# A change to a kernel

A Trainium2 kernel in raw Bass for eight cores. Each change is traced through the code before it is run; then its result is given, and at the end why.

## The inputs

From the reference program:

~~~python
D_MODEL = 1024
BATCH = 1
SEQ = 1024
DEPTH = 1
N_HEADS_A = 16
N_KV_A = 2
HEAD_DIM_A = 64
GROUP_A = N_HEADS_A // N_KV_A
CMP_BLOCK = 32
CMP_STRIDE = 16
CMP_HIDDEN = 128
SEL_BLOCK = 64
SEL_TOPK = 16
WINDOW = 512
Q_BLOCK = 128
N_HEADS_R = 4
KEY_DIM_R = 128
VAL_DIM_R = 256
RET_CHUNK = 128
D_FF = ((8 * D_MODEL + 767) // 768) * 256
ROPE_THETA = 10000.0
EPS = 1e-6
NEG = -1e30
BIG = 1e9
W_Q_A = N_HEADS_A * HEAD_DIM_A
W_KV_A = 3 * 2 * N_KV_A * HEAD_DIM_A
W_G_A = 3 * N_HEADS_A
W_Q_R = N_HEADS_R * KEY_DIM_R
W_K_R = N_HEADS_R * KEY_DIM_R
W_V_R = N_HEADS_R * VAL_DIM_R
W_G_R = N_HEADS_R * VAL_DIM_R
W_MERGE = 2 * D_MODEL
IN_WIDTHS = (W_Q_A, W_KV_A, W_G_A, W_Q_R, W_K_R, W_V_R, W_G_R, W_MERGE)
IN_SPLITS = tuple(int(v) for v in np.cumsum(IN_WIDTHS)[:-1])
N_IN = sum(IN_WIDTHS)
kernel_name = "nsa_retention_gated_hybrid_block"
_drawn_inputs = setup_inputs
def setup_inputs(seed: int = 0) -> dict:
    key = jax.random.key(seed)
    ks = jax.random.split(key, 20)
    f32 = jnp.float32
    L = DEPTH
    nrm = lambda k, shape, s: jax.random.normal(k, shape, f32) * s
    gain = lambda k: 1.0 + 0.1 * jax.random.normal(k, (L, D_MODEL), f32)
    cmp_in = CMP_BLOCK * HEAD_DIM_A
    return {
        "x": jax.random.normal(ks[0], (BATCH, SEQ, D_MODEL), f32),
        "g_pre_mix": gain(ks[1]),
        "w_in": nrm(ks[2], (L, D_MODEL, N_IN), D_MODEL ** -0.5),
        "cmp_pos_k": nrm(ks[3], (L, CMP_BLOCK, HEAD_DIM_A), 0.1),
        "cmp_w1_k": nrm(ks[4], (L, cmp_in, CMP_HIDDEN), cmp_in ** -0.5),
        "cmp_w2_k": nrm(ks[5], (L, CMP_HIDDEN, HEAD_DIM_A), CMP_HIDDEN ** -0.5),
        "cmp_pos_v": nrm(ks[6], (L, CMP_BLOCK, HEAD_DIM_A), 0.1),
        "cmp_w1_v": nrm(ks[7], (L, cmp_in, CMP_HIDDEN), cmp_in ** -0.5),
        "cmp_w2_v": nrm(ks[8], (L, CMP_HIDDEN, HEAD_DIM_A), CMP_HIDDEN ** -0.5),
        "w_branch_a": nrm(ks[9], (L, N_HEADS_A * HEAD_DIM_A, D_MODEL), (N_HEADS_A * HEAD_DIM_A) ** -0.5),
        "w_branch_b": nrm(ks[10], (L, N_HEADS_R * VAL_DIM_R, D_MODEL), (N_HEADS_R * VAL_DIM_R) ** -0.5),
        "w_out": nrm(ks[11], (L, D_MODEL, D_MODEL), D_MODEL ** -0.5),
        "g_post_mix": gain(ks[12]),
        "g_pre_ffn": gain(ks[13]),
        "w_ffn_gate": nrm(ks[14], (L, D_MODEL, D_FF), D_MODEL ** -0.5),
        "w_ffn_up": nrm(ks[15], (L, D_MODEL, D_FF), D_MODEL ** -0.5),
        "w_ffn_down": nrm(ks[16], (L, D_FF, D_MODEL), D_FF ** -0.5),
        "g_post_ffn": gain(ks[17]),
    }
def setup_inputs(seed=0):
    import zlib
    import numpy as np
    out = dict(_drawn_inputs(seed))
    spreads = {}
    factors = {'cmp_pos_k': 8.0}
    for name, (base, spread) in spreads.items():
        noise = np.random.default_rng([zlib.crc32(name.encode()), seed]).standard_normal(out[name].shape)
        drawn = base * np.exp(spread * noise) if base else spread * noise
        out[name] = __import__('jax').numpy.asarray(drawn.astype(out[name].dtype))
    for name, factor in factors.items():
        out[name] = (out[name] * factor).astype(out[name].dtype)
    return out
~~~

## The kernel

This version passes the check below. Parts that the changes do not touch are left out, as marked.

~~~python
from contextlib import ExitStack
import concourse.bass as bass
from concourse import mybir
F32 = mybir.dt.float32
FR = mybir.dt.float32r
ALU = mybir.AluOpType
ACT = mybir.ActivationFunctionType
AX = mybir.AxisListType
P = 128
CORES = 8
S = 1024
D = 1024
KC = D // P
CH = S // P
# ... lines 15 to 18 left out
DH = 64
# ... lines 20 to 26 left out
FCH = FF // 256
# ... lines 28 to 30 left out
BLOCK = 2048
B_KV, B_KR, B_KW, B_QA, B_GATE, B_QR, B_VR, B_FILL = 0, 2, 4, 5, 9, 10, 12, 16
FILLERS = ("gate",) * 2 + ("merge",) * 4 + ("b",) * 2
N_FILL, FIRST_B = len(FILLERS), FILLERS.index("b")
B_WA = B_FILL + 2 * N_FILL
B_WO, B_FFN = B_WA + 4, B_WA + 8
# ... lines 37 to 39 left out
NB = B_FFN + 3 * FCH
B_W1 = NB
ATT_SPLITS = range(B_FILL + 4, B_WA + 3)
POOL_SPLITS = [B_QA + 2, B_FILL + 1, B_FILL + 2, B_FILL + 3, *ATT_SPLITS, B_FFN + 2, *DOWN[:-3]]
WHOLE = (B_WO, B_WO + 1)
BLOCK_WIDTH = {b: KC * 48 if b == B_GATE else BLOCK for b in range(NB)}
DVE_HI = list(ATT_SPLITS)[1::2]
JOIN = {B_WO: 6, B_WO + 1: 7, B_WO + 2: 8}
SLOT, _round = list(range(6)), [0, 1, 2, 3]
for _b in range(6, NB):
    SLOT.append(JOIN[_b] if _b in JOIN else _round.pop(0))
    _round.append(SLOT[-1])
SLOT_USE = [SLOT[:b + 1].count(SLOT[b]) for b in range(NB)]
# ... lines 53 to 56 left out
C_ID = 48
C_MASK = C_ID + P
N_MASK = 2 * P + DH
C_W2K, C_W2V = C_MASK + N_MASK, C_MASK + N_MASK + P
# ... lines 61 to 63 left out
N_CONST = C_DEC + RH * P
def layer(nc, xt_d, x_d, w_d, const_d, rope_d, pad_d, gain_d, out_d):
    with ExitStack() as ctx:
        def sem(name):
            return ctx.enter_context(nc.semaphore(name))
        def tile(scope, name, shape, dt=F32):
            return scope.enter_context(nc.sbuf_tensor(name, [P, *shape], dt))
# ... lines 71 to 77 left out
        const = tile(ctx, "const_table", [N_CONST])
# ... lines 79 to 85 left out
        ident = const[:, C_ID:C_ID + P]
# ... lines 87 to 116 left out
        w1 = [tile(sc2a, f"cmp_w1_{c}", [BLOCK]) for c in "kv"]
# ... lines 118 to 121 left out
        kk = tile(sc2, "sel_k_hi_twice", [KV, S], FR)
        kkw = tile(sc2, "win_cmp_k_hi_twice", [KV, NWIN * P + DH], FR)
        klo = tile(sc2, "sel_k_lo_pad", [KV, S], FR)
        klw = tile(sc2, "win_cmp_k_lo_pad", [KV, NWIN * P + DH], FR)
        kch, kcl = kkw[:, :, NWIN * P:], klw[:, :, NWIN * P:]
        maskr = tile(sc2, "masks_r", [N_MASK], FR)
        identr = tile(sc2, "ident_r", [P], FR)
        gates = tile(sc2, "gates", [3 * HEADS])
        sc2b = ExitStack()
        kcs = tile(sc2b, "cmp_in_k", [KV, 16 * CPITCH])
        vcs = tile(sc2b, "cmp_in_v", [KV, 16 * CPITCH])
        qrow = tile(sc2b, "q_rows", [D])
        qt = tile(sc2b, "q_rope_part", [HALF])
        qrr = tile(sc2b, "ret_q_rows", [RH * P])
        GH = tile(sc2b, "ret_state_pre_hi", [KC, P], FR)
        GL = tile(sc2b, "ret_state_pre_lo", [KC, P], FR)
        vo = tile(sc2b, "ret_v_own", [2, DV])
        Rf = tile(sc2b, "ret_state", [2, DV])
        im = tile(sc2b, "ret_inner", [RH * P])
        qdT = tile(sc2b, "ret_q_T", [RH * P])
        kT = tile(sc2b, "ret_k_T", [RH * P])
        hb = tile(sc2b, "cmp_bias", [2])
        hid = tile(sc2b, "cmp_hidden", [2, KV * NCMP])
        sc2b.close()
        sc3 = ExitStack()
        q2 = tile(sc3, "q_hi_lo", [HEADS, P], FR)
        q1 = tile(sc3, "q_hi_one", [4, P], FR)
        Pw = tile(sc3, "probs_win_cmp", [3, NWIN * P + DH])
        Ps = tile(sc3, "probs_sel", [3, S])
        pth.append(tile(sc3, "probs_T_hi_odd", [2, HALF], FR))
        ptl = [tile(sc3, f"probs_T_lo_{i}", [2, HALF], FR) for i in ("even", "odd")]
        nm, ls, li = (tile(sc3, n, [2, 3]) for n in ("neg_max", "row_sum", "row_sum_inv"))
        rg = tile(sc3, "row_weight", [4, 3])
        ya, yb, yT = (tile(sc3, n, [P]) for n in ("att_y_near", "att_y_far", "att_y_T"))
        sc3.close()
        sc2.close()
        scv.close()
        sco = ExitStack()
        vS = tile(sco, "sel_v_hi_lo", [CH, KV, P], FR)
        vW = tile(sco, "win_v_hi_lo", [NWIN, KV, P], FR)
        vC = tile(sco, "cmp_v_hi_lo", [KV, P], FR)
        sco.close()
        scb.close()
        scg = ExitStack()
        glog = tile(scg, "ret_gate", [D])
        scg.close()
        sc4 = ExitStack()
        turned = [(tile(sc4, f"rows_T_hi{i}", [KC, P], FR), tile(sc4, f"rows_T_lo{i}", [KC, P], FR)) for i in range(2)]
        slots += weight_slots(sc4, "late", 1)
        gain = tile(sc4, "gain_rows", [3, D])
        mixT = tile(sc4, "mix_T", [4, P])
        tile(sc4, "left_free", [256])
        tile(sc4, "gates_and_branches_in_place", [4 * D])
        slots += weight_slots(sc4, "last", 2)
# ... lines 176 to 192 left out
        w1_loaded = [sem("cmp_w1_k_loaded"), sem("cmp_w1_v_loaded")]
        block_hi, block_hi_dve = sem("block_hi"), sem("block_hi_dve")
        block_lo, block_lo_pool = sem("block_lo"), sem("block_lo_pool")
        multiplied = sem("blocks_multiplied")
# ... lines 197 to 207 left out
        def n_mult(b):
            return b - 4
        def load_sp(sp, b):
            before = earlier(b)
            if before is not None and before < 5:
                sp.wait_ge(*((kv_done, CH) if before < B_KR else (kr_done, CH)))
            elif before is not None:
                sp.wait_ge(multiplied, n_mult(before))
            if b == B_WO:
                sp.wait_ge(multiplied, n_mult(B_FILL + 2 * FIRST_B - 1))
            elif b in JOIN:
                sp.wait_ge(att_s, 2 * HEADS)
            sp.dma_start(raw_of(b), w_d[b, :, 0:BLOCK_WIDTH[b]]).then_inc(raw_loaded[SLOT[b]], 16)
        def split_act(act, b):
            act.wait_ge(raw_loaded[SLOT[b]], 16 * SLOT_USE[b])
            nc.scalar.activation(split_of(b)[0], raw_of(b), ACT.Copy).then_inc(block_hi, 1)
        def half_split_act(act, b, half):
# ... lines 225 to 227 left out
            done = nc.scalar.activation(split_of(b)[0][:, at], raw_of(b)[:, at], ACT.Copy)
# ... lines 229 to 233 left out
        def wait_hi(engine, b):
            if b in DVE_HI:
                engine.wait_ge(block_hi_dve, DVE_HI.index(b) + 1)
            else:
                engine.wait_ge(block_hi, sum(e not in DVE_HI and e not in WHOLE for e in range(b + 1)))
# ... lines 239 to 255 left out
        def split_dve(dve, b):
            wait_hi(dve, b)
            hi, lo = split_of(b)
            nc.vector.tensor_tensor(lo, raw_of(b), hi.bitcast(F32), ALU.subtract).then_inc(block_lo, 1)
# ... lines 260 to 263 left out
        def project_pe(pe, out, xh, xl, b, n, per, k0=0, k1=KC, wait=True, count=True):
            for k in range(k0, k1):
# ... lines 266 to 273 left out
                if count and r == per - 1:
                    mm.then_inc(multiplied, 1)
# ... lines 276 to 325 left out
        def x_hi_act(act, c, first=False):
# ... lines 327 to 332 left out
            nc.scalar.activation(x_of(c)[0][:, k], xt[:, c % 2, k], ACT.Copy).then_inc(x_hi, 1)
# ... lines 334 to 341 left out
        def keys_hi_act(act, c):
# ... lines 343 to 345 left out
            nc.scalar.activation(kph[:, c % 2, :], key_rows(c), ACT.Copy).then_inc(kp_hi, 1)
        def rows_hi_act(act, c):
            if c >= 1:
                act.wait_ge(g_done, KC * c)
            nc.scalar.activation(xsh[:], xr[:, c % 2, :], ACT.Copy).then_inc(xs_hi, 1)
        def stage1_act(act):
# ... lines 352 to 355 left out
            nc.scalar.activation(split_of(0)[0][:, 0:BLOCK // 2], raw_of(0)[:, 0:BLOCK // 2], ACT.Copy).then_inc(first_hi, 1)
            x_hi_act(act, 0)
            act.wait_ge(raw_loaded[0], 16)
            nc.scalar.activation(split_of(0)[0][:, BLOCK // 2:], raw_of(0)[:, BLOCK // 2:], ACT.Copy).then_inc(block_hi, 1)
            for b in (1, 2, 3):
                split_act(act, b)
# ... lines 362 to 364 left out
            for c in range(CH):
# ... lines 366 to 370 left out
                for dst, at in ((vs, 2 * P), (vcr, 3 * P), (rows, 0)):
                    w = 2 * P if dst is rows else P
                    done = nc.scalar.activation(dst[:, c, :], ps[:, c % 2, at:at + w], ACT.Copy, scale=rstd[:, c:c + 1])
# ... lines 374 to 382 left out
                for h in range(RH):
                    at = slice(h * P, (h + 1) * P)
                    nc.scalar.activation(key_rows(c)[:, at], ps[:, 3 + c % 2, at], ACT.Copy,
                                         scale=kscale[:, c, h:h + 1]).then_inc(kr_out, 1)
                if c >= WIN0:
                    act.wait_ge(kw_done, c - WIN0 + 1)
                    nc.scalar.activation(wrows[:, :, c - WIN0, :], ps[:, 2, 0:2 * P].rearrange("p (a n) -> p a n", a=2), ACT.Copy,
# ... lines 390 to 396 left out
                if c in (1, 3):
                    split_act(act, B_KW if c == 1 else B_QA)
# ... lines 399 to 407 left out
        def x_scale_dve(dve, c):
# ... lines 409 to 412 left out
            decay = const[:, C_DK + RH * c:C_DK + RH * (c + 1)]
# ... lines 414 to 419 left out
        def state_dve(dve, c):
            for f in range(KC):
                i = KC * c + f
                dve.wait_ge(g_done, i + 1)
                g = const[:, C_GT + f:C_GT + f + 1]
# ... lines 425 to 436 left out
        def stage1_dve(dve):
# ... lines 438 to 446 left out
            for b in (1, 2, 3):
                split_dve(dve, b)
# ... lines 449 to 451 left out
            for c in range(CH):
# ... lines 453 to 466 left out
                if c in (1, 3):
                    split_dve(dve, B_KW if c == 1 else B_QA)
# ... lines 469 to 485 left out
        def x_gain_pool(pool, c, first=False):
# ... lines 487 to 491 left out
            g = const[:, C_GT + k.start:C_GT + k.stop].unsqueeze(2).to_broadcast([P, k.stop - k.start, P])
# ... lines 493 to 513 left out
        def stage1_sp(sp):
            def x_turned(c, k, loaded):
                sp.dma_start(xt[:, c % 2, k], xt_d[c, :, k.start * P:k.stop * P].rearrange("p (k n) -> p k n", n=P)).then_inc(loaded, 16)
            def x_rows(c):
                sp.dma_start(xr[:, c % 2, :], x_d[c * P:(c + 1) * P, :]).then_inc(xr_loaded[c % 2], 16)
            sp.dma_start(const[:, 0:C_ID], const_d[:, 0:C_ID]).then_inc(gains_loaded, 16)
            x_turned(0, x_part(0, True), x_first_loaded)
            sp.dma_start(raw_of(0)[:, 0:BLOCK // 2], w_d[0, :, 0:BLOCK // 2]).then_inc(first_loaded, 16)
            x_turned(0, x_part(0, False), xt_loaded[0])
            sp.dma_start(raw_of(0)[:, BLOCK // 2:], w_d[0, :, BLOCK // 2:]).then_inc(raw_loaded[0], 16)
            for b in (1, 2, 3):
                load_sp(sp, b)
            x_turned(1, x_part(1, False), xt_loaded[1])
            x_rows(0)
            sp.dma_start(rope[:], rope_d).then_inc(rope_loaded, 16)
            x_rows(1)
            sp.dma_start(const[:, C_ID:], const_d[:, C_ID:]).then_inc(consts_loaded, 16)
            for c in range(2, CH):
                sp.wait_ge(x_lo, x_n(c - 2))
                x_turned(c, x_part(c, False), xt_loaded[c % 2])
                sp.wait_ge(xs_lo, c - 1)
                x_rows(c)
                if c == 2:
                    load_sp(sp, 4)
                    load_sp(sp, 5)
        qa_out, gate_out, qr_out = sem("q_out"), sem("gate_out"), sem("ret_q_out")
        q_roped, qr_roped = sem("q_roped"), sem("ret_q_roped")
        t_done, t_act, t_dve = sem("turned"), sem("turned_act"), sem("turned_dve")
        pads_set, c2_set = sem("pads_set"), sem("stage2_consts_set")
        gs_hi, gs_lo = sem("ret_pre_hi"), sem("ret_pre_lo")
        cmp_pos, cmp_hb, cmp_hid, cmp_kv, cmp_out, cmp_lo = (
            sem("cmp_positions"), sem("cmp_bias"), sem("cmp_hidden"), sem("cmp_kv"), sem("cmp_kv_out"), sem("cmp_k_lo"))
# ... lines 546 to 555 left out
        def turn_pe(pe, i, sources):
# ... lines 557 to 561 left out
            for j, src in enumerate(sources):
                mm = nc.tensor.transpose(ps[:, t_bank(i), j * P:(j + 1) * P], src, ident)
# ... lines 564 to 566 left out
        def values_pe(pe, h):
# ... lines 568 to 574 left out
            project_pe(pe, ps[:, vr_bank(h), 0:DV], XH, XL, B_VR + h, DV, 8, count=False)
        def state_values_pe(pe, h):
            pe.wait_ge(gs_lo, h + 1)
            project_pe(pe, ps[:, vr_bank(h), DV:2 * DV], GH, GL, B_VR + h, DV, 8, wait=False)
        def hidden_of(t):
            return ps[:, t, 0:KV * (NCMP + 2)].rearrange("p (v n) -> p v n", v=KV)
        def mlp_pe(pe, t):
            pe.wait_ge(qa_out, t + 1)
            pe.wait_ge(w1_loaded[t], 16)
# ... lines 584 to 586 left out
            src = (kcs, vcs)[t]
            for j in range(16):
                at = 2 * j % 16 * CPITCH + j // 8
                mm = nc.tensor.matmul(hidden_of(t), w1[t][:, j * P:(j + 1) * P], src[:, :, at:at + NCMP + 2],
# ... lines 591 to 610 left out
        Q_BANKS, CMP_BANK = (2, 0), 1
        def turn_q_pe(pe, g):
            pe.wait_ge(q_roped, g + 1)
            pe.wait_ge(*((gate_out, 1) if g == 0 else (cmp_hid, 1)))
            for j in range(4):
                mm = nc.tensor.transpose(ps[:, Q_BANKS[g], j * P:(j + 1) * P],
                                         qrow[:, (4 * g + j) * P:(4 * g + j + 1) * P], ident)
            mm.then_inc(tq_done, 1)
        def stage2_pe(pe):
# ... lines 620 to 623 left out
            for g in range(2):
                pe.wait_ge(kv_out, OWN + g)
                project_pe(pe, ps[:, g, :], XH, XL, B_QA + 2 * g, HALF, 4)
# ... lines 627 to 656 left out
            nc.tensor.matmul(ps[:, CMP_BANK, 0:KV * NCMP], const[:, C_W2K:C_W2K + P], hid[:, 0, :], start=True, stop=True)
            for v in range(KV):
                mm = nc.tensor.matmul(ps[0:NCMP, CMP_BANK, 256 + v * DH:256 + (v + 1) * DH],
                                      hid[:, 1, v * NCMP:(v + 1) * NCMP], const[:, C_W2V:C_W2V + DH], start=True, stop=True)
# ... lines 661 to 673 left out
        def turned_keys_act(act, i):
            hi, _, at, w = turned_keys(i)
            act.wait_ge(t_done, i + 1)
            for v in range(KV):
                half = slice(64 * v, 64 * v + 64)
                done = nc.scalar.activation(hi[half, v, at], ps[half, t_bank(i), 0:w], ACT.Copy)
# ... lines 680 to 694 left out
        def turned_cmp_act(act, i):
            act.wait_ge(t_done, i + 1)
            nc.scalar.activation(turned_cmp(i)[:, 0], by_offset(i, slice(0, 64)), ACT.Copy).then_inc(t_act, 1)
# ... lines 698 to 700 left out
        def state_split_act(act, h):
            if h >= 1:
                act.wait_ge(multiplied, n_mult(B_VR + h - 1))
            else:
                act.wait_ge(g_added, KC * OWN)
            nc.scalar.activation(GH[:], G[:, :, h * P:(h + 1) * P], ACT.Copy).then_inc(gs_hi, 1)
# ... lines 707 to 709 left out
        def value_out_act(act, h):
            act.wait_ge(multiplied, n_mult(B_VR + h))
            if h >= 2:
                act.wait_ge(o_done, h - 1)
            nc.scalar.activation(vo[:, h % 2, :], ps[:, vr_bank(h), 0:DV], ACT.Copy, scale=rs_own).then_inc(vo_out, 1)
# ... lines 715 to 717 left out
        def hidden_act(act, t):
            act.wait_ge(cmp_mlp, t + 1)
            nc.scalar.activation(hb[:, t:t + 1], hidden_of(t)[:, 0, NCMP + 1:NCMP + 2], ACT.Copy).then_inc(cmp_hb, 1)
# ... lines 721 to 723 left out
        def o_out_act(act, h):
            act.wait_ge(o_done, h + 1)
            nc.scalar.activation(ret[:, h, :], ps[:, O_BANKS[h], 0:DV], ACT.Copy).then_inc(o_out, 1)
        def stage2_act(act):
            for b in range(B_QA + 1, B_GATE + 1):
                split_act(act, b)
# ... lines 730 to 732 left out
            act.wait_ge(multiplied, n_mult(B_QA + 1))
            act.wait_ge(aq_scale, 1)
            nc.scalar.activation(qrow[:, 0:HALF], ps[:, 0, :], ACT.Copy, scale=aqscale[:]).then_inc(qa_out, 1)
            split_act(act, B_QR)
            act.wait_ge(multiplied, n_mult(B_QA + 3))
            nc.scalar.activation(qrow[:, HALF:D], ps[:, 1, :], ACT.Copy, scale=aqscale[:]).then_inc(qa_out, 1)
            split_act(act, B_QR + 1)
# ... lines 740 to 742 left out
            split_act(act, B_VR)
            act.wait_ge(multiplied, n_mult(B_GATE))
            nc.scalar.activation(gates[:], ps[:, 2, 0:48], ACT.Copy, scale=rs_own).then_inc(gate_out, 1)
            state_split_act(act, 0)
            act.wait_ge(multiplied, n_mult(B_QR + 1))
            act.wait_ge(q_scale, 1)
            for h in range(RH):
                at = slice(h * P, (h + 1) * P)
                nc.scalar.activation(qrr[:, at], ps[:, 3, at], ACT.Copy, scale=qscale[:, h:h + 1]).then_inc(qr_out, 1)
            split_act(act, B_VR + 1)
            turned_keys_act(act, T_KW0)
            turned_keys_act(act, T_KW1)
            act.wait_ge(t_done, T_K + 1)
            nc.scalar.activation(kT[:, 0:256], ps[:, t_bank(T_K), 0:256], ACT.Copy).then_inc(t_act, 1)
            value_out_act(act, 0)
            state_split_act(act, 1)
            split_act(act, B_VR + 2)
            value_out_act(act, 1)
            state_split_act(act, 2)
            hidden_act(act, 0)
            act.wait_ge(t_done, T_Q + 1)
            nc.scalar.activation(qdT[:, 0:256], ps[:, t_bank(T_Q), 0:256], ACT.Copy).then_inc(t_act, 1)
            turned_q_act(act, 0)
            split_act(act, B_VR + 3)
# ... lines 767 to 775 stand in the diff
            nc.scalar.activation(kch[:, :, 0:NCMP], ps[:, CMP_BANK, 0:KV * NCMP].rearrange("p (v n) -> p v n", v=KV), ACT.Copy)\
                .then_inc(cmp_out, 1)
            nc.scalar.activation(vC[0:NCMP, :, 0:DH], ps[0:NCMP, CMP_BANK, 256:256 + P].rearrange("p (v n) -> p v n", v=KV),
                                 ACT.Copy).then_inc(cmp_out, 1)
            o_out_act(act, 0)
            o_out_act(act, 1)
            split_act(act, B_FILL + 2)
            value_out_act(act, 3)
            exp_act(act, 0, 0)
            exp_act(act, 0, 1)
            o_out_act(act, 2)
            split_act(act, B_FILL + 3)
            exp_act(act, 1, 0)
            o_out_act(act, 3)
            exp_act(act, 1, 1)
        def turned_q_act(act, g):
            act.wait_ge(tq_done, g + 1)
# ... lines 793 to 802 stand in the diff
                src = ps[64 * a:64 * a + 64, Q_BANKS[g], :].rearrange("p (h n) -> p h n", h=4)
                done = nc.vector.tensor_tensor(q2[64:128, 8 * g + a:8 * g + 8:2, :], src,
                                               q2[0:64, 8 * g + a:8 * g + 8:2, :].bitcast(F32), ALU.subtract)
            done.then_inc(q_lo, 1)
        def stats_dve(dve, h):
            dve.wait_ge(o_out, h + 1)
            nc.vector.bn_stats(bst[:, h, :], ret[:, h, :]).then_inc(bn, 1)
        def stage2_dve(dve):
            split_dve(dve, B_QA + 1)
            split_dve(dve, B_QA + 3)
            split_dve(dve, B_GATE)
            turned_keys_dve(dve, T_KS0)
            turned_cmp_dve(dve, T_KC0)
            turned_cmp_dve(dve, T_VC0)
            for t, x in enumerate((kcs, vcs)):
                pos = const[:, C_POS + 16 * t:C_POS + 16 * (t + 1)].rearrange("p (n r) -> p r n", n=2)
                for v in range(KV):
                    spare = x[0:64, v, :].rearrange("p (r e n) -> p r e n", e=2, n=CPITCH)[:, :, :, NCMP + 1:]
                    for e in range(2):
                        done = nc.vector.tensor_copy(spare[:, :, e, :], pos[64 * e:64 * e + 64])
                done.then_inc(cmp_pos, 1)
            split_dve(dve, B_QR)
            split_dve(dve, B_QR + 1)
# ... lines 826 to 834 stand in the diff
            turned_keys_dve(dve, T_KW1)
            dve.wait_ge(t_act, T_K + 1)
            nc.vector.tensor_copy(kT[:, 256:512], ps[:, t_bank(T_K), 256:512]).then_inc(t_dve, 1)
            state_out_dve(dve, 0)
            state_split_dve(dve, 1)
            split_dve(dve, B_VR + 2)
            for t in (klo, klw):
                nc.vector.memset(t[64:128].bitcast(F32), 0.0).then_inc(pads_set, 1)
            state_out_dve(dve, 1)
            state_split_dve(dve, 2)
            dve.wait_ge(t_act, T_Q + 1)
            nc.vector.tensor_copy(qdT[:, 256:512], ps[:, t_bank(T_Q), 256:512]).then_inc(t_dve, 1)
            turned_q_dve(dve, 0)
# ... lines 848 to 869 stand in the diff
            nc.vector.reciprocal(gates[:], gates[:]).then_inc(g_inv, 1)
            dve.wait_ge(g_inv, 1)
            nc.vector.tensor_scalar(gates[:, 0:48:3], gates[:, 0:48:3], const[:, C_VALID:C_VALID + 1], None, ALU.mult)\
                .then_inc(g_ok, 1)
            dve.wait_ge(g_ok, 1)
            dve.wait_ge(cmp_out, 2)
            dve.wait_ge(pads_set, 3)
            nc.vector.tensor_tensor(kcl[0:64, :, 0:NCMP], ps[0:64, CMP_BANK, 0:KV * NCMP].rearrange("p (v n) -> p v n", v=KV),
# ... lines 878 to 884 stand in the diff
            weights_dve(dve, 0, 0)
            weights_dve(dve, 0, 1)
            max_dve(dve, 1, 0)
            max_dve(dve, 1, 1)
            weights_dve(dve, 1, 0)
            weights_dve(dve, 1, 1)
        def norm_stats_dve(dve):
            dve.wait_ge(bn, RH)
            for h in range(RH):
                nc.vector.bn_aggr(mv[:, h, :], bst[:, h, :]).then_inc(agg, 1)
            dve.wait_ge(agg, RH)
            nc.vector.tensor_scalar(lnv[:, 0, :], mv[:, :, 1], EPS, None, ALU.add).then_inc(ln_ve, 1)
        def norm_dve(dve, h):
            if h == 0:
                dve.wait_ge(ln_std, 1)
                nc.vector.reciprocal(lnv[:, 2, :], lnv[:, 1, :]).then_inc(ln_rs, 1)
                dve.wait_ge(ln_rs, 1)
            nc.vector.tensor_scalar(ret[:, h, :], ret[:, h, :], mv[:, h, 0:1], lnv[:, 2, h:h + 1],
                                    ALU.subtract, ALU.mult).then_inc(ret_ln, 1)
        def norm_pool(pool):
            pool.wait_ge(ret_ln, RH)
            pool.wait_ge(r_silu, 1)
            flat = ret[:].rearrange("p h e -> p (h e)")
            nc.gpsimd.tensor_tensor(flat, flat, glog[:], ALU.mult).then_inc(r_y, 1)
        def stage2_pool(pool):
            split_pool(pool, B_QA + 2)
            pool.wait_ge(qa_out, 1)
            rope_pool(pool, qrow[:, 0:HALF], qt[:], const[:, C_ROPEA:C_ROPEA + 96], 8, 32, q_roped)
            for t, (i, x) in enumerate(((T_KC1, kcs), (T_VC1, vcs))):
                pool.wait_ge(t_act, i + 1)
# ... lines 915 to 923 stand in the diff
            pool.wait_ge(qr_roped, 1)
            pool.wait_ge(qa_out, 2)
            rope_pool(pool, qrow[:, HALF:D], qt[:], const[:, C_ROPEA:C_ROPEA + 96], 8, 32, q_roped)
            pool.wait_ge(pads_set, 2)
            for v in range(KV):
                pool.dma_start(klo[64:65, v, :], pad_d).then_inc(pads_loaded, 16)
                pool.dma_start(klw[64:65, v, 0:NWIN * P], pad_d[:, WIN0 * P:S]).then_inc(pads_loaded, 16)
            pool.wait_ge(t_act, T_KW1 + 1)
            for v in range(KV):
                there, here = slice(64 * (1 - v), 64 * (1 - v) + 64), slice(64 * v, 64 * v + 64)
                for x in (kk, kkw):
                    w = S if x is kk else NWIN * P
                    pool.dma_start(x[there, v, 0:w], x[here, v, 0:w]).then_inc(keys_twice, 16)
            for n, (x, v) in enumerate(((vs[:], vS), (wrows[:, 1], vW))):
                x = x.rearrange("p c (v d) -> p c v d", v=KV)
                nc.gpsimd.tensor_copy(v[:, :, :, 0:DH], x).then_inc(v_hi, 1)
                pool.wait_ge(v_hi, n + 1)
                nc.gpsimd.tensor_tensor(v[:, :, :, DH:P], x, v[:, :, :, 0:DH].bitcast(F32), ALU.subtract).then_inc(v_lo, 1)
        tq_done, q_hi, q_lo, q_set = sem("q_turned"), sem("q_hi"), sem("q_lo"), sem("q_rows_set")
        att_s, att_nm, att_exp = sem("att_scores"), sem("att_neg_max"), sem("att_exp")
# ... lines 944 to 946 left out
        y_T, y_hi, att_y = sem("att_y_T"), sem("att_y_T_hi"), sem("att_y_T_lo")
# ... lines 948 to 966 left out
            taken_ = last_ % KC == 0 and s_ > 0 and (s_ == 1 or FILL_TO[-2] < last_ or
                                                     last_ // KC in (4, 5) and FILL_TO[-4] < last_)
            FILL_TO.append(last_ if taken_ or s_ == 0 else
                           min(round(KC + (FILL - KC) * (s_ + 1) / FILL_STEPS), (last_ // KC + 1) * KC, FILL))
        FILLED_AT = [-1] + [min(s_ for s_ in range(STEPS) if FILL_TO[s_] >= KC * (j + 1)) for j in range(1, N_FILL)]
        BLOCK_AT = [-1, -1] + [min(s_ for s_ in range(STEPS) if FILL_TO[s_] >= 4 * (i + 1)) for i in range(2, 2 * N_FILL)]
        SPLIT_AT = {b: BLOCK_AT[b - 4 - B_FILL] + 4 + (b == B_FILL + 5) for b in ATT_SPLITS}
        assert max(SPLIT_AT.values()) + 1 < STEPS
        NORM_AT, TURN_AT = FILLED_AT[1] + 1, (FILLED_AT[3] + 1, FILLED_AT[4] + 1)
        assert FILL_TO[-1] == FILL and TURN_AT[-1] < STEPS
        def scores_pe(pe, p, part):
            kv = p * KV // HEADS
            qa, qb = q2[:, p, :], q1[:, p % 4, :]
            def keys(out, k_hi, k_lo, masks):
                nc.tensor.matmul(out, qa, k_hi, start=True, stop=False)
                for col, w, m in masks:
                    nc.tensor.matmul(out[:, col:col + w], identr[:], m, start=False, stop=False)
# ... lines 984 to 990 stand in the diff
                keys(ps[:, 0, :], kk[:, kv, 0:HALF], klo[:, kv, 0:HALF], [])
                keys(ps[:, 1, :], kk[:, kv, HALF:S], klo[:, kv, HALF:S], [(3 * P, P, diag)]).then_inc(att_s, 1)
            else:
                keys(ps[:, 2, :], kkw[:, kv, 0:HALF], klw[:, kv, 0:HALF], [(0, P, edge)])
                keys(ps[:, 3, 0:P + DH], kkw[:, kv, HALF:], klw[:, kv, HALF:], [(0, P + DH, last)]).then_inc(att_s, 1)
        def probs_pe(pe, s):
            p, g = step(s)
            pe.wait_ge(*((att_exp, 3 * p + 1) if g < 2 else (att_p, p + 1)))
            if s >= 2:
                pe.wait_ge(pt_lo, s - 1)
            for j, (kind, kb) in enumerate(GROUPS[g]):
                w = DH if kind == "cmp" else P
                mm = nc.tensor.transpose(ps[0:w, T_BANK + s % 2, j * P:(j + 1) * P],
                                         (Ps if kind == "sel" else Pw)[:, p % 3, kb * P:kb * P + w], ident)
            if g == 3:
                mm = nc.tensor.transpose(ps[:, T_BANK + s % 2, 2 * P:3 * P], rg[:, p % 4, 1:2].to_broadcast([P, P]), ident)
            mm.then_inc(att_t, 1)
# ... lines 1008 to 1023 left out
        def fill_pe(pe, m0, m1):
            for m in range(m0, m1):
# ... lines 1026 to 1033 left out
                project_pe(pe, ps[:, F_BANK, :], hi, lo, B_FILL + 2 * j, HALF, 4, k, k + 1)
        def first_scores_pe(pe):
            pe.wait_ge(pads_loaded, 4 * 16)
            pe.wait_ge(keys_twice, 4 * 16)
            pe.wait_ge(c2_set, 6)
# ... lines 1039 to 1057 left out
        def probs_act(act, s):
# ... lines 1059 to 1063 left out
            if g == 3:
                if s >= 8:
                    act.wait_ge(y_sum, 2 * (s // 8) - 1)
                nc.scalar.activation(wsel[:, s % 2, :], ps[:, T_BANK + s % 2, 2 * P:3 * P], ACT.Copy).then_inc(w_sel, 1)
            nc.scalar.activation(pth[u % 2][:, s % 2, 0:w], ps[:, T_BANK + s % 2, 0:w], ACT.Copy).then_inc(pt_hi, 1)
# ... lines 1069 to 1076 left out
        def exp_act(act, p, part):
            def exp(kind, out, src):
                b = BR[kind]
                nc.scalar.activation(out, src, ACT.Exp, bias=nm[:, p % 2, b:b + 1],
# ... lines 1081 to 1086 left out
            if part == 0:
                exp("sel", Ps[:, p % 3, :], two_banks(0))
# ... lines 1089 to 1091 left out
        def fill_act(act, j):
            act.wait_ge(multiplied, n_mult(B_FILL + 2 * j + 1))
# ... lines 1094 to 1098 left out
            nc.scalar.activation(dst[:, at * HALF:(at + 1) * HALF], ps[:, F_BANK, :], ACT.Copy, scale=scale).then_inc(fill_out, 1)
        def pair_hi_act(act, pair):
            act.wait_ge(y_T, pair + 1)
            nc.scalar.activation(turned[1][0][:, pair, :], yT[:], ACT.Copy).then_inc(y_hi, 1)
        def pair_sum_dve(dve, pair):
# ... lines 1104 to 1110 left out
            for a in range(2):
                here, at = slice(64 * a, 64 * a + 64), slice(a * P, (a + 1) * P)
                for part, out in ((a, ya), (1 - a, yb)):
# ... lines 1114 to 1116 left out
        def pair_add(engine, ops, pair):
            engine.wait_ge(y_sum, 2 * pair + 2)
            if pair >= 1:
                engine.wait_ge(y_hi, pair)
                engine.wait_ge(att_y, pair)
            ops.tensor_tensor(yT[:], ya[:], yb[:], ALU.add).then_inc(y_T, 1)
        def pair_lo(engine, ops, pair):
            engine.wait_ge(y_hi, pair + 1)
            hi, lo = turned[1]
            ops.tensor_tensor(lo[:, pair, :], yT[:], hi[:, pair, :].bitcast(F32), ALU.subtract).then_inc(att_y, 1)
# ... lines 1127 to 1152 left out
        def max_dve(dve, p, part):
            i = p % 2
            dve.wait_ge(att_s, 2 * p + part + 1)
# ... lines 1156 to 1166 left out
            if p >= 4:
                dve.wait_ge(att_t, turned_by(p - 4, 1))
            for n, b in enumerate(branches):
                dve.wait_ge(att_c, 3 * p + 1 + part + n)
                nc.vector.tensor_scalar(rg[:, p % 4, b:b + 1], li[:, i, b:b + 1], 1e30, gates[:, 3 * p + b:3 * p + b + 1],
                                        ALU.min, ALU.mult).then_inc(att_w, 1)
        def weigh_pool(pool, p):
            pool.wait_ge(att_w, 3 * p + 3)
            for kind, at in (("win", slice(0, NWIN * P)), ("cmp", slice(NWIN * P, NWIN * P + DH))):
                x = Pw[:, p % 3, at]
                w = rg[:, p % 4, BR[kind]:BR[kind] + 1].to_broadcast([P, at.stop - at.start])
                done = nc.gpsimd.tensor_tensor(x, x, w, ALU.mult)
            done.then_inc(att_p, 1)
        def stage3_pool(pool):
            split_pool(pool, B_FILL + 1)
            for p in range(2):
                split_pool(pool, B_FILL + 2 + p)
# ... lines 1184 to 1190 stand in the diff
                    weigh_pool(pool, next_part(s - 1)[0])
                if s % 8 == 6 and s >= 8:
                    pair_lo(pool, nc.gpsimd, s // 8 - 1)
                if s == NORM_AT + RH:
                    norm_pool(pool)
                for b in SPLIT_AT:
                    if s in (SPLIT_AT[b], SPLIT_AT[b] + 1):
                        half_split_pool(pool, b, s - SPLIT_AT[b])
        def stage3_dve(dve):
            for s in range(STEPS):
                if s % 2 == 1 and s >= 3 and s - 2 + 8 <= STEPS:
                    weights_dve(dve, *next_part(s - 3))
                probs_dve(dve, s)
                if s % 2 == 0 and s + 8 < STEPS:
                    max_dve(dve, *next_part(s))
                for b in DVE_HI:
                    if s == SPLIT_AT[b] - 1:
# ... lines 1208 to 1232 left out
        def rows_pe(pe, i, src):
            if i >= 1:
                pe.wait_ge(tr_lo, i if i < 3 else i - 1)
            for j in range(4):
                mm = nc.tensor.transpose(ps[:, ROW_BANKS[i], j * P:(j + 1) * P],
                                         src[:, (4 * (i % 2) + j) * P:(4 * (i % 2) + j + 1) * P], ident)
# ... lines 1239 to 1248 left out
        def rows_act(act, i):
            hi, _, bank = turned_of(i)
            act.wait_ge(tr, i + 1)
            nc.scalar.activation(mixT[:] if i == 2 else hi, bank, ACT.Copy).then_inc(tr_hi, 1)
# ... lines 1253 to 1264 left out
        def mix_whole_pe(pe, b, bank):
# ... lines 1266 to 1270 left out
            mm.then_inc(multiplied, 1)
# ... lines 1272 to 1275 left out
        def ffn_down_pe(pe, j):
# ... lines 1277 to 1289 left out
            mm.then_inc(multiplied, 1)
        def ffn_turn_pe(pe, j):
# ... lines 1292 to 1294 left out
            for t in range(2):
                mm = nc.tensor.transpose(ps[:, hidden_bank(j), t * P:(t + 1) * P], hd[:, j % 2, t * P:(t + 1) * P], ident)
            mm.then_inc(f_t, 1)
        def stage4_pe(pe):
            def turn_rows(i, done, src):
                pe.wait_ge(done, i % 2 + 1)
                rows_pe(pe, i, src)
            pe.wait_ge(att_exp, 3 * HEADS)
            pv_pe(pe, PV_GROUPS - 1)
            rows_project_pe(pe, "att", B_WA, 4, 0)
            rows_project_pe(pe, "att", B_WA + 1, 5, 0)
            rows_project_pe(pe, "att", B_WA + 2, 4, 1)
            rows_project_pe(pe, "att", B_WA + 3, 5, 1, 0, 3)
            turn_rows(2, mixed, mix)
            rows_project_pe(pe, "att", B_WA + 3, 5, 1, 3, 4)
            mix_whole_pe(pe, B_WO, 6)
            turn_rows(3, mixed, mix)
            mix_whole_pe(pe, B_WO + 1, 7)
            rows_project_pe(pe, "mix", B_WO + 2, 6, 1)
            rows_project_pe(pe, "mix", B_WO + 3, 7, 1)
# ... lines 1315 to 1332 left out
        def sq_act(act, src, col, junk, done):
            nc.scalar.activation(junk, src, ACT.Square, accum_out=tot[:, col:col + 1]).then_inc(done, 1)
        def sqrt_ready_act(act):
            nc.scalar.activation(tot[:, 15:16], const[:, C_VALID:C_VALID + 1], ACT.Sqrt).then_inc(sqrt_ready, 1)
        def ffn_splits(j):
            def until(i):
                return min(GATE_UP[i][1] + 5, NB - 3) if i < FCH - 1 else NB - 2
            return range(until(j - 1) if j else B_FFN + 6, until(j))
        def stage4_act(act):
            def splits(blocks):
                for b in blocks:
                    split_act(act, b)
            pair_hi_act(act, HEADS // 2 - 1)
            splits(range(ATT_SPLITS.stop, B_WO))
            sqrt_ready_act(act)
            rows_act(act, 2)
            splits(range(B_WO + 2, B_FFN))
            rows_act(act, 3)
            splits(range(B_FFN, B_FFN + 2))
            for g in range(2):
                act.wait_ge(multiplied, n_mult(B_WO + 2 + g))
                sq_act(act, ps[:, 6 + g, :], g, junk4[:, g * HALF:(g + 1) * HALF], o_sq)
            root_act(act, 0, o_sq, o_ms, o_rms)
            split_act(act, B_FFN + 2)
# ... lines 1357 to 1364 left out
            split_act(act, B_FFN + 5)
            for j in range(FCH):
                splits(ffn_splits(j))
                act.wait_ge(multiplied, n_mult(GATE_UP[j][1]))
# ... lines 1369 to 1375 left out
            splits(range(NB - 2, NB))
# ... lines 1377 to 1379 left out
            for g in range(2):
                act.wait_ge(*((first_out, 1) if g == 0 else (multiplied, n_mult(DOWN[-1]))))
# ... lines 1382 to 1388 left out
        def hidden_hi_act(act, j):
            act.wait_ge(f_t, j + 1)
            if j >= 2:
                act.wait_ge(multiplied, n_mult(DOWN[j - 2]))
            nc.scalar.activation(hth[:, j % 2, :], ps[:, hidden_bank(j), 0:256], ACT.Copy).then_inc(f_hi, 1)
# ... lines 1394 to 1404 left out
        def stage4_dve(dve):
            def splits(blocks):
                for b in blocks:
                    if b not in POOL_SPLITS:
                        split_dve(dve, b)
            def half(g):
                return slice(g * HALF, (g + 1) * HALF)
            splits(range(ATT_SPLITS.stop, B_WO))
            dve.wait_ge(m_sig, 1)
            for g in range(2):
                dve.wait_ge(multiplied, n_mult(B_WA + 2 + g))
# ... lines 1416 to 1419 left out
            split_dve(dve, B_WO + 2)
            rows_dve(dve, 3)
            splits((B_WO + 3, B_FFN))
# ... lines 1423 to 1434 left out
            split_dve(dve, B_FFN + 1)
# ... lines 1436 to 1442 left out
            split_dve(dve, B_FFN + 3)
# ... lines 1444 to 1458 left out
            for j in (FCH - 2, FCH - 1):
                split_dve(dve, NB - FCH + j)
# ... lines 1461 to 1471 left out
                                               in1=x2[:, half(g)], op0=ALU.mult, op1=ALU.add).then_inc(e_y, 1)
        def stage4_pool(pool):
            pool.wait_ge(m_sig, 1)
            pool.wait_ge(pv_done, PV_GROUPS)
            nc.gpsimd.tensor_tensor(tb[:], ret[:].rearrange("p h e -> p (h e)"), mlog[:, D:2 * D], ALU.mult).then_inc(b_out, 1)
            pool.dma_start(gain[:, 1, :], gain_d[:, 1, :]).then_inc(late_loaded, 16)
            pool.dma_start(xown[:], x_d[OWN * P:S, :]).then_inc(late_loaded, 16)
            pool.dma_start(gain[:, 0, :], gain_d[:, 0, :]).then_inc(mid_loaded, 16)
            pool.wait_ge(late_loaded, 32)
            nc.gpsimd.tensor_tensor(xg[:], xown[:], gain[:, 1, :], ALU.mult).then_inc(x_gained, 1)
            pool.wait_ge(x_gained, 1)
            pool.wait_ge(mid_loaded, 16)
            nc.gpsimd.tensor_tensor(gain[:, 1, :], gain[:, 1, :], gain[:, 0, :], ALU.mult).then_inc(x_gained, 1)
            pool.dma_start(gain[:, 2, :], gain_d[:, 2, :]).then_inc(end_loaded, 16)
            for b in POOL_SPLITS:
                if b > B_WO:
                    split_pool(pool, b)
# ... lines 1489 to 1495 stand in the diff
                sp.dma_start(out_d[:, g * HALF:(g + 1) * HALF], y[:, g * HALF:(g + 1) * HALF]).then_inc(stored, 16)
            sp.wait_ge(stored, 32)
        @block.gpsimd
        def _(pool):
            stage1_pool(pool)
            stage2_pool(pool)
            stage3_pool(pool)
            stage4_pool(pool)
        @block.tensor
        def _(pe):
            stage1_pe(pe)
            stage2_pe(pe)
            stage3_pe(pe)
            stage4_pe(pe)
        @block.scalar
        def _(act):
            stage1_act(act)
# ... lines 1513 to 1521 left out
def kernel(**inputs):
# ... lines 1523 to 1561 left out
    assert len(blocks) == NB + 2
# ... lines 1563 to 1572 left out
    const = np.zeros((P, N_CONST), np.float32)
    const[:, C_GT:C_GT + KC] = a["g_pre_mix"][0].reshape(KC, P).T
    j_tok = np.arange(S).reshape(CH, P)
    dk = np.exp(log_g[None, None, :] * (OWN * P - 1.0 - j_tok)[:, :, None])
    dk[OWN] = 1.0
    const[:, C_DK:C_DK + RH * CH] = dk.transpose(1, 0, 2).reshape(P, -1)
    const[:, C_DQ:C_DQ + RH] = np.exp(log_g[None, :] * (i[:, None] + 1.0)) * P ** -0.5
    const[:, C_ID:C_ID + P] = np.eye(P)
    const[:, C_MASK:C_MASK + P] = np.where(i[None, :] > i[:, None], neg, 0)
    const[:, C_MASK + P:C_MASK + 2 * P] = np.where(i[None, :] <= i[:, None], neg, 0)
    const[:, C_W2K:C_W2K + P] = np.concatenate([a["cmp_w2_k"][0]] * 2, 1)
    const[:, C_W2V:C_W2V + DH] = a["cmp_w2_v"][0]
    const[:, C_POS:C_POS + 32] = np.concatenate([a[f"cmp_pos_{c}"][0].reshape(16, P).T for c in "kv"], 1)
    dec = np.where(i[None, None, :] >= i[None, :, None], np.exp(-log_g[:, None, None] * (i[None, :, None] + 1.0)), 0.0)
    const[:, C_DEC:C_DEC + RH * P] = dec.transpose(1, 0, 2).reshape(P, -1)
    maps = []
    for core in range(CORES):
        first = (OWN - core) * P
        xl = np.zeros((S, D), np.float32)
        xl[first:] = x[:S - first]
        pos = np.maximum(np.arange(S) - first, 0)
# ... lines 1594 to 1596 left out
        c = const.copy()
        c[:, C_MASK + 2 * P:C_MASK + N_MASK] = np.where(seen, 0, neg)
# ... lines 1599 to 1602 left out
        maps.append({
# ... lines 1604 to 1608 left out
            "pad": np.where(np.arange(S) < first, neg, np.float32(0)).reshape(1, S).astype(np.float32),
# ... lines 1610 to 1616 left out
    return np.concatenate([r.results[c]["out"] for c in range(CORES)], 0).reshape(1, S, D)
~~~

## The check

Each version is built for the chip and then run in the instruction-level simulator with its race detector on. The run must end, and the outputs must be finite and agree with the reference within bounds. A version can fail by a data race, a semaphore race, a deadlock, NaN or inf, wrong values, a read of memory that it has not written, or a refusal by the build. The simulator fills memory that was never written with NaN and refuses most reads of bytes that still belong to an earlier tile.

## Change 1, to the kernel above

~~~diff
--- before.py
+++ after.py
@@ -767,9 +767,9 @@
             turned_q_act(act, 1)
             value_out_act(act, 2)
             state_split_act(act, 3)
+            split_act(act, B_FILL)
             hidden_act(act, 1)
             nc.scalar.activation(gates[:], gates[:], ACT.Exp, scale=-1.0).then_inc(g_exp, 1)
-            split_act(act, B_FILL)
             split_act(act, B_FILL + 1)
             act.wait_ge(cmp_kv, 1)
             act.wait_ge(c2_set, 6)
@@ -793,10 +793,11 @@
             for a in range(2):
                 src = ps[64 * a:64 * a + 64, Q_BANKS[g], :].rearrange("p (h n) -> p h n", h=4)
                 nc.scalar.activation(q2[0:64, 8 * g + a:8 * g + 8:2, :], src, ACT.Copy).then_inc(q_hi, 1)
-        def query(engine, ops, p):
-            if p >= 4:
-                engine.wait_ge(att_s, 2 * (p - 4) + 2)
-            ops.tensor_copy(q1[0:64, p % 4, :], q2[0:64, p, :].bitcast(F32)).then_inc(q_set, 1)
+                if g == 0:
+                    nc.scalar.activation(q1[0:64, a:4:2, :], src[:, 0:2, :], ACT.Copy).then_inc(q_set, 2)
+        def query_pool(pool, p):
+            pool.wait_ge(att_s, 2 * (p - 4) + 2)
+            nc.gpsimd.tensor_copy(q1[0:64, p % 4, :], q2[0:64, p, :].bitcast(F32)).then_inc(q_set, 1)
         def turned_q_dve(dve, g):
             dve.wait_ge(q_hi, 2 * g + 2)
             for a in range(2):
@@ -826,9 +827,13 @@
             turned_keys_dve(dve, T_KS1)
             dve.wait_ge(kr_roped, CH)
             nc.vector.tensor_scalar(qscale[:], const[:, C_DQ:C_DQ + RH], rs_own, None, ALU.mult).then_inc(q_scale, 1)
-            split_dve(dve, B_VR)
             turned_cmp_dve(dve, T_KC1)
             turned_cmp_dve(dve, T_VC1)
+            split_dve(dve, B_VR)
+            nc.vector.tensor_copy(maskr[:, 0:P], const[:, C_MASK + P:C_MASK + 2 * P]).then_inc(c2_set, 1)
+            nc.vector.tensor_copy(maskr[:, P:2 * P], const[:, C_MASK:C_MASK + P]).then_inc(c2_set, 1)
+            nc.vector.tensor_copy(maskr[:, 2 * P:], const[:, C_MASK + 2 * P:C_MASK + N_MASK]).then_inc(c2_set, 1)
+            nc.vector.tensor_copy(identr[:], ident).then_inc(c2_set, 1)
             state_split_dve(dve, 0)
             split_dve(dve, B_VR + 1)
             turned_keys_dve(dve, T_KW0)
@@ -848,22 +853,17 @@
             dve.wait_ge(in_done, 1)
             nc.vector.tensor_tensor(im[:], ps[:, INNER_BANK, :], const[:, C_DEC:C_DEC + RH * P], ALU.mult).then_inc(im_out, 1)
             split_dve(dve, B_VR + 3)
-            nc.vector.tensor_copy(maskr[:, 0:P], const[:, C_MASK + P:C_MASK + 2 * P]).then_inc(c2_set, 1)
-            nc.vector.tensor_copy(maskr[:, P:2 * P], const[:, C_MASK:C_MASK + P]).then_inc(c2_set, 1)
-            nc.vector.tensor_copy(maskr[:, 2 * P:], const[:, C_MASK + 2 * P:C_MASK + N_MASK]).then_inc(c2_set, 1)
-            nc.vector.tensor_copy(identr[:], ident).then_inc(c2_set, 1)
             nc.vector.memset(vC[0:64].bitcast(F32), 0.0).then_inc(c2_set, 1)
             nc.vector.memset(kch.bitcast(F32), 0.0).then_inc(c2_set, 1)
             nc.vector.memset(kcl[0:64].bitcast(F32), 0.0).then_inc(pads_set, 1)
             turned_q_dve(dve, 1)
             state_out_dve(dve, 2)
             state_split_dve(dve, 3)
+            split_dve(dve, B_FILL)
             dve.wait_ge(cmp_mlp, 2)
             nc.vector.memset(q1[64:128].bitcast(F32), 0.0).then_inc(q_zero, 1)
             dve.wait_ge(q_zero, 1)
             nc.vector.memset(q1[64:65].bitcast(F32), 1.0).then_inc(q_one, 1)
-            for p in range(4):
-                query(dve, nc.vector, p)
             dve.wait_ge(g_exp, 1)
             nc.vector.tensor_scalar(gates[:], gates[:], 1.0, None, ALU.add).then_inc(g_one, 1)
             dve.wait_ge(g_one, 1)
@@ -878,7 +878,6 @@
                                     kch[0:64, :, 0:NCMP].bitcast(F32), ALU.subtract).then_inc(cmp_lo, 1)
             nc.vector.tensor_tensor(vC[0:NCMP, :, DH:P], ps[0:NCMP, CMP_BANK, 256:256 + P].rearrange("p (v n) -> p v n", v=KV),
                                     vC[0:NCMP, :, 0:DH].bitcast(F32), ALU.subtract).then_inc(cmp_lo, 1)
-            split_dve(dve, B_FILL)
             state_out_dve(dve, 3)
             max_dve(dve, 0, 0)
             max_dve(dve, 0, 1)
@@ -915,9 +914,6 @@
                 pool.wait_ge(t_dve, i + 1)
                 pool.wait_ge(cmp_pos, t + 1)
                 pool.dma_start(x[64:128, :, 0:15 * CPITCH], x[0:64, :, CPITCH:16 * CPITCH]).then_inc(cmp_up[t], 16)
-            pool.wait_ge(multiplied, n_mult(B_QA))
-            for t in range(2):
-                pool.dma_start(w1[t][:], w_d[B_W1 + t]).then_inc(w1_loaded[t], 16)
             pool.wait_ge(q_roped, 1)
             pool.wait_ge(qr_out, RH)
             rope_pool(pool, qrr[:], qt[:], const[:, C_ROPER:C_ROPER + 192], RH, 64, qr_roped)
@@ -984,7 +980,7 @@
                 return nc.tensor.matmul(out, qb, k_lo, start=False, stop=True)
             edge, diag, last = maskr[:, 0:P], maskr[:, P:2 * P], maskr[:, P:N_MASK]
             if part == 0:
-                pe.wait_ge(q_set, p + 1)
+                pe.wait_ge(q_set, max(p + 1, 4))
             if p >= 1:
                 pe.wait_ge(att_exp, 3 * p - 2 if part == 0 else 3 * p)
             if part == 0:
@@ -1184,7 +1180,7 @@
                 weigh_pool(pool, p)
             for s in range(STEPS):
                 if s % 4 == 1 and s // 4 + 4 < HEADS:
-                    query(pool, nc.gpsimd, s // 4 + 4)
+                    query_pool(pool, s // 4 + 4)
                 if s % 8 == 3 and s >= 8:
                     pair_add(pool, nc.gpsimd, s // 8 - 1)
                 if s % 4 == 3 and s + 6 < STEPS:
@@ -1489,7 +1485,13 @@
         @block.sync
         def _(sp):
             stage1_sp(sp)
-            for b in (*range(6, B_WA), B_WO, *range(B_WA, B_WA + 3), B_WO + 1, B_WO + 2, B_WA + 3, *range(B_WO + 3, NB)):
+            for b in range(6, B_FILL):
+                if b in (13, 15):
+                    sp.wait_ge(multiplied, n_mult(B_QA))
+                    t = (b - 13) // 2
+                    sp.dma_start(w1[t][:], w_d[B_W1 + t]).then_inc(w1_loaded[t], 16)
+                load_sp(sp, b)
+            for b in (*range(B_FILL, B_WA), B_WO, *range(B_WA, B_WA + 3), B_WO + 1, B_WO + 2, B_WA + 3, *range(B_WO + 3, NB)):
                 load_sp(sp, b)
             for g in range(2):
                 sp.wait_ge(e_y, g + 1)
~~~

### Trace

1. The hunks, in order.
 - `stage2_act`: `split_act(act, B_FILL)` moves ahead of `hidden_act(act, 1)`; touches `block_hi`.
 - `turned_q_act`: for g = 0, ScalarE now writes `q1[0:64, a:4:2, :]` from PSUM bank 2, `then_inc(q_set, 2)`. `query` becomes `query_pool`.
 - `stage2_dve`: `split_dve(dve, B_VR)` goes behind the two `turned_cmp_dve` calls; the four mask and identity copies (`c2_set`) move up beside it.
 - `stage2_dve`, later: those copies leave, `split_dve(dve, B_FILL)` moves up, and the four `query(dve, ...)` calls go.
 - `stage2_dve`: the old `B_FILL` split is removed.
 - `stage2_pool`: the two `w1` DMAs and their wait go.
 - `scores_pe`: waits `max(p + 1, 4)` on `q_set`.
 - `stage3_pool`: renamed call.
 - `sync`: the `w1` DMAs are issued before blocks 13 and 15.

2. The `B_FILL` splits. `wait_hi` counts non-DVE, non-WHOLE blocks in order. ScalarE still splits 15, then 16, then 17, because only `hidden_act` and the gate Exp are crossed. On VectorE the lo sequence is B_VR+3, B_FILL, with no other `split_dve` between the old and new places. `block_lo` therefore rises in the same order. Could the earlier splits block on something later? ScalarE needs `raw_loaded` of block 16; its slot was last used by 12, the first value block, multiplied before `value_out_act(act, 0)` passed. No cycle appears.

3. The moved `B_VR` split. Between its two places VectorE makes only the `turned_cmp_dve` calls, which follow `t_done` on TensorE. Whether those turnings come before any use of block 12 stands in unprinted lines of `stage2_pe`. ScalarE's printed order has `split_act(act, B_VR)` late, and the only later users are `values_pe` and `state_values_pe`. Nothing printed closes a cycle.

4. The `c2_set` copies. All six increments come from VectorE: four copies and two memsets. Readers wait for 6, so reordering among them cannot release a reader early. `maskr` and `identr` are SBUF tiles and the source `const` was loaded in stage 1. What earlier tile, if any, shares their bytes is not printed; `kk`, `klo` and neighbours in the same scope are already being written by then.

5. The `w1` loads on SP. Round slots: 6→0, 7→1, 8→2, 9→3, 10→0, 11→1, 12→2, 13→3, 14→0, 15→1. Before block 13, SP has passed block 12's wait `n_mult(8)` = 4, so `n_mult(B_QA)` = 1 is already met. Before block 15 it has passed `n_mult(10)` = 6. Do these loads wait on `mlp_pe`? No: the values 4 and 6 come from the query and ret-query blocks. The signal is 16 per DMA, one semaphore per tile. The Pool waits that once stood ahead of these DMAs (`t_act`, `t_dve`, `cmp_pos`) concerned `kcs` and `vcs`; whether an earlier tile under `w1` needed them is not shown.

6. The `q_set` count. a = 0 adds 2, a = 1 adds 2: total 4. `max(p + 1, 4)` gives 4 for p = 0..3, and 5 for p = 4. `query_pool` for p = 4 waits `att_s` ≥ 2, which TensorE reaches only after waiting `q_set` ≥ 4. So Pool's increment to 5 is ordered behind ScalarE's two. The increment of 2 is unusual: the Trainium skill's overview gives compute semaphores an increment of 1, but no line shows the builder refusing 2, so no fault follows from it here.

7. Shape and value of the new ScalarE write. `src` is `[64, 4, 128]`; `src[:, 0:2, :]` gives local heads 0 and 1, which `q2` stores as heads a and a+2. `q1[0:64, a:4:2, :]` holds slots a and a+2. Counts are 2 x 128 on both sides and the rounding to FR is the same as in `q2`. Start partitions 0 and 64 already occur in the `q2` write. Values agree.

8. Who owns `q1`'s bytes at that moment? `sc2b.close()` comes directly before `sc3 = ExitStack()`, so `q2` and `q1`, the first tiles of `sc3`, reuse the bytes of the first tiles of `sc2b`: `kcs`, `vcs`. `kcs` is `KV * 16 * CPITCH` floats. The spare columns from `NCMP + 1` take two positions, so `CPITCH = NCMP + 3`; with NCMP = (1024 − 32)/16 + 1 = 63 that is 66, and `kcs` spans 2 x 16 x 66 = 2112 floats. `q2` is 16 x 128 = 2048 floats, all inside `kcs`. `q1` is floats 2048..2559, which covers the last 64 of `kcs` and floats 0..447 of `vcs`.

9. Is `vcs` dead when ScalarE writes `q1`? `mlp_pe(pe, 1)` reads it: `src = (kcs, vcs)[t]`, `at = 2 * j % 16 * CPITCH + j // 8`, over all partitions, for `src[:, :, at:at + NCMP + 2]`. Row 0 at j = 0 is columns 0..64, row 2 at j = 1 is 132..196, both under `q1`. Its end is marked by `cmp_mlp` = 2.

10. The old order: VectorE ran `dve.wait_ge(cmp_mlp, 2)`, then the `q1[64:128]` memset, then the `query` calls. So every write of `q1` sat behind `cmp_mlp` 2. The new ScalarE writes sit in `turned_q_act(act, 0)`. Before them on ScalarE stands `hidden_act(act, 0)`, which waits only `cmp_mlp` ≥ 1, covering `kcs`. `hidden_act(act, 1)`, with `cmp_mlp` ≥ 2, comes after `turned_q_act(act, 1)`, `value_out_act(act, 2)`, `state_split_act(act, 3)` and now a split.

11. Could `tq_done` ≥ 1 carry the order? Only if TensorE issues `mlp_pe(pe, 1)` before `turn_q_pe(pe, 0)`; the skill's TensorE page says matmuls complete in program order. Those calls lie in the left-out lines of `stage2_pe`. Printed evidence points the other way: `turn_q_pe(0)` needs only `q_roped` 1 and `gate_out`, while `mlp_pe(1)` needs `qa_out` 2 and the second `w1` load; ScalarE collects the first hidden, both turned query groups, another value block and state split, then the second hidden; and VectorE still waits `cmp_mlp` 2 for `q1[64:128]` although it has already passed `turned_q_dve(dve, 1)`. No printed wait orders the `q1` write behind the `vcs` reads.

12. Remaining places. `q1[64:128]` memsets touch other partitions than the ScalarE write. `query_pool` for p ≥ 4 keeps its `att_s` wait. Neither adds a conflict.

13. Weighing: counts, shapes and loads hold up. The fault expected is the write of `q1[0:64]` over `vcs` while the second compression matmuls may still read it, having lost the `cmp_mlp` 2 wait. The race detector should report this before any wrong value is compared; the only escape is an unprinted TensorE order.

Verdict before the run: it fails with a data race (chance of passing: 15 in 100).

### Result

The version failed with a data race.

~~~text
RaceCondition: Single-core race (core 0)
WRITE(q_hi_one) without proper synchronization with prior op READ(cmp_in_v) that updates cmp_in_v_lower to 16, but this WRITE only waited on cmp_in_v_lower >= 0. The prior op is SDMA packets on SWDGE queue 0 (qPoolDynamic) engines 0,1,2,3,4,5,6,7,8,9,10,11,12,13,14,15 (#1 on engine 0).
Prior Instruction I-439 :  PL DMACopy wait:S[cmp_positions]>=2 out=[dt.float32@cmp_in_v_set+135168:[[2112, 64], [1056, 2], [1, 990]]] in=[dt.float32@cmp_in_v_set+66:[[2112, 64], [1056, 2], [1, 990]]] queue=qPoolDynamic mode=Copy oob_is_err=True cce_op=AluOpType.bypass single_packet=False ant_dge_precooked=False  update:S[cmp_in_v_lower]+=16
Current Instruction I-3923 : ACT Activation out=[dt.float32r@q_hi_one_set:[[512, 64], [256, 2], [1, 128]]] in=[dt.float32@ps_set+1024:[[4096, 64], [1, 256]], 0, 1, 0] func=ActivationFunctionType.Copy  update:S[q_rows_set]+=2
~~~

## Trying a fix

Steps 8 and 10 found it: I-3923, ScalarE's `q_set` += 2 write of `q1`, lacks `cmp_mlp` 2. I-439, Pool's upward `vcs` copy, is another reader step 9 omitted; its `cmp_up[1]` reaches 16 unwaited. Writing `q1` from `q2` behind `hidden_act(act, 1)` supplies order without an earlier, possibly deadlocking wait.

~~~diff
--- before.py
+++ after.py
@@ -770,4 +770,8 @@
             split_act(act, B_FILL)
             hidden_act(act, 1)
+            act.wait_ge(q_hi, 4)
+            for a in range(2):
+                nc.scalar.activation(q1[0:64, 2 * a:2 * a + 2, :], q2[0:64, 2 * a:2 * a + 2, :].bitcast(F32),
+                                     ACT.Copy).then_inc(q_set, 2)
             nc.scalar.activation(gates[:], gates[:], ACT.Exp, scale=-1.0).then_inc(g_exp, 1)
             split_act(act, B_FILL + 1)
@@ -794,6 +798,4 @@
                 src = ps[64 * a:64 * a + 64, Q_BANKS[g], :].rearrange("p (h n) -> p h n", h=4)
                 nc.scalar.activation(q2[0:64, 8 * g + a:8 * g + 8:2, :], src, ACT.Copy).then_inc(q_hi, 1)
-                if g == 0:
-                    nc.scalar.activation(q1[0:64, a:4:2, :], src[:, 0:2, :], ACT.Copy).then_inc(q_set, 2)
         def query_pool(pool, p):
             pool.wait_ge(att_s, 2 * (p - 4) + 2)
~~~

`hidden_act(act, 1)` already waits `cmp_mlp` 2, which likely follows the DMA's 16 through an unprinted wait in `mlp_pe`. Both `turned_q_act` calls have issued four `q_hi` increments, so the new wait can end and orders the `q2` reads. `q_set` still totals 4 before Pool adds to it. The remaining risk is a hidden second fault in the moved `w1` loads or `c2_set` copies, whose older tiles are partly unprinted; passing remains likelier. Chance of passing: 84 in 100.

The patched version passed the check.

The run shows that the missing order, also behind the Pool copy, holds once ScalarE has passed `hidden_act(act, 1)`. That it comes through a wait in `mlp_pe` remains an inference from left-out lines. The patched version was not run on a chip. It is a cure. It gives up the early `q1` write from PSUM but keeps the work off VectorE. `q_hi` 4 asks for more than heads 0 to 3 need; 2 covers them. The possible deadlock of an earlier wait was not run.

## Why change 1 failed

The overlap lies in slot 2 of `q1`: floats 2304..2431, which are `vcs` floats 192..319 and inside the copy's first range, 66..1055. A tile on a closed scope's bytes may be written only once every earlier read and write of the bytes that the write touches has ended. `dve.wait_ge(cmp_mlp, 2)` protected the old `query` writes.

On a chip nothing orders the write either: the Trainium skill's DMA page makes the full semaphore count the proof of completion. That harm is not run.

The trace in hindsight. Steps 8 to 10 decided it: the tile arithmetic (2048, 2112 and `CPITCH` 66, the last two confirmed by the message's 2112, 1056 and 66) and the lost `cmp_mlp` 2 wait.

The trace expected the reader to be the second compression matmuls; the message names the Pool DMA that reads `vcs` beforehand, which the trace never tested. Same tile, same missing wait.

Step 11 leaned on left-out `stage2_pe` lines. ScalarE having reached 0 on `cmp_in_v_lower` settles that no TensorE order carried the DMA's end to it. Step 6's doubt is settled as well: the build accepted `q_rows_set` += 2. Steps 3 and 5 rest on unprinted lines, but the patched version keeps those moves and passed, so the check found no fault in them.

To carry over. When a write moves to another engine or earlier point, work out in floats which closed-scope tile lies under it, and list every earlier read and write of the overlapping bytes, DMAs included. Then check that a wait at the new place orders the write behind each of them, as the old place did.
